# A change to a kernel

A Trainium2 kernel in raw Bass. Each change is traced through the code before it is run; then its result is given, and at the end why.

## The inputs

From the reference program:

~~~python
D_MODEL = 1024
BATCH = 1
SEQ = 256
DEPTH = 2
N_MIXERS = 2
N_RWKV = (DEPTH + N_MIXERS - 1) // N_MIXERS
N_NSA = DEPTH // N_MIXERS
N_VRES = N_RWKV - 1
NORM_EPS = 1e-6
MLP_HIDDEN = 4 * D_MODEL
RWKV_HEAD_DIM = 64
RWKV_HEADS = D_MODEL // RWKV_HEAD_DIM
RWKV_GN_EPS = 64e-5
LORA_DECAY = max(32, int(round(1.8 * D_MODEL ** 0.5 / 32)) * 32)
LORA_ICLR = max(32, int(round(1.8 * D_MODEL ** 0.5 / 32)) * 32)
LORA_VRES = max(32, int(round(1.3 * D_MODEL ** 0.5 / 32)) * 32)
LORA_GATE = max(32, int(round(0.6 * D_MODEL ** 0.8 / 32)) * 32)
NSA_HEAD_DIM = 64
NSA_HEADS = D_MODEL // NSA_HEAD_DIM
NSA_KV_HEADS = NSA_HEADS // 4
NSA_GROUP = NSA_HEADS // NSA_KV_HEADS
CMP_BLOCK = 32
CMP_STRIDE = 16
CMP_HIDDEN = 2 * NSA_HEAD_DIM
SLC_BLOCK = 64
N_SELECT = 16
WINDOW = 512
Q_BLOCK = 64
SEL_BIG = 1e9
NSA_Q_COLS = NSA_HEADS * NSA_HEAD_DIM
NSA_KV_COLS = NSA_KV_HEADS * NSA_HEAD_DIM
NSA_IN_COLS = NSA_Q_COLS + 6 * NSA_KV_COLS + 3 * NSA_HEADS
~~~

The reference program's inputs, by name, type and shape:

~~~text
x: float32 [1, 256, 1024]
mix_norm: float32 [2, 1024]
mlp_norm: float32 [2, 1024]
mlp_w1: float32 [2, 1024, 4096]
mlp_w2: float32 [2, 4096, 1024]
rwkv_mu: float32 [1, 6, 1024]
rwkv_w_in: float32 [1, 1024, 3072]
rwkv_w0: float32 [1, 1024]
rwkv_w1: float32 [1, 1024, 64]
rwkv_w2: float32 [1, 64, 1024]
rwkv_a0: float32 [1, 1024]
rwkv_a1: float32 [1, 1024, 64]
rwkv_a2: float32 [1, 64, 1024]
rwkv_v0: float32 [0, 1024]
rwkv_v1: float32 [0, 1024, 32]
rwkv_v2: float32 [0, 32, 1024]
rwkv_g1: float32 [1, 1024, 160]
rwkv_g2: float32 [1, 160, 1024]
rwkv_k_k: float32 [1, 1024]
rwkv_k_a: float32 [1, 1024]
rwkv_r_k: float32 [1, 16, 64]
rwkv_ln_w: float32 [1, 1024]
rwkv_ln_b: float32 [1, 1024]
rwkv_w_out: float32 [1, 1024, 1024]
nsa_w_in: float32 [1, 1024, 2608]
nsa_cmp_pe: float32 [1, 2, 32, 64]
nsa_cmp_w1: float32 [1, 2, 2048, 128]
nsa_cmp_w2: float32 [1, 2, 128, 64]
nsa_q_norm: float32 [1, 64]
nsa_k_norm: float32 [1, 3, 64]
nsa_w_out: float32 [1, 1024, 1024]
~~~

## The kernel

This version passes the check below. Parts that the changes do not touch are left out, as marked.

~~~python
import math
from contextlib import ExitStack
import concourse.bass as bass
import numpy as np
from concourse import mybir
P = 128
D = 1024
T = 256
FT = D // P
TT = T // P
HID = 4 * D
HT = HID // P
HD = 64
H = D // HD
# ... lines 15 to 20 stand in the diff
CB, CS = 32, 16
NB = T // CS - 1
NQ, NKV = D, HKV * HD
NG = 3 * H
EPS, GN_EPS = 1e-6, 64e-5
# ... lines 26 to 28 left out
FLOOR = -1e25
SLOPES = [2.0 ** (-8.0 * (h + 1) / H) for h in range(H)]
UE = 1024
RING = 4
GW = 256
# ... lines 34 to 53 stand in the diff
    dist = []
    for q in range(TT):
        d = (q * P + i)[:, None] - np.arange((q + 1) * P)[None, :]
        dist.append(np.where(d >= 0, d, FAR))
    cols["dist"] = np.concatenate(dist, 1)
    end = np.arange(16) * CS + CB - 1
    adc = np.empty((P, TT, H, 16))
    for q in range(TT):
        d = (q * P + i)[:, None] - end[None, :]
        d = np.where((d >= 0) & (np.arange(16) < NB)[None, :], d, FAR)
        for h in range(H):
            adc[:, q, h] = -SLOPES[h] * d
    cols["adc"] = adc.reshape(P, -1)
    cols["unit"] = np.eye(P)
    cols["shift"] = np.eye(P, k=1) - np.eye(P)
    cols["last"] = (i[:, None] == P - 1) & (np.arange(2)[None, :] == 0)
    at, off = {}, 0
    for n, v in cols.items():
        at[n] = (off, v.shape[1])
        off += v.shape[1]
    return np.concatenate([np.asarray(v, np.float32) for v in cols.values()], 1), at
# ... lines 75 to 82 stand in the diff
CONST_N = _o
def rwkv_nsa_trunk(nc, t, out):
    f32, r32 = mybir.dt.float32, mybir.dt.float32r
    ALU = mybir.AluOpType
    ACT = mybir.ActivationFunctionType
# ... lines 88 to 91 left out
    def place(name, shape, off=None, dt=f32):
        size = 4 * int(np.prod(shape[1:]))
        if off is None:
            off = base[0]
            base[0] = (off + size + 63) // 64 * 64
        return nc.alloc_sbuf_tensor_at(name, shape, dt, offset=off)
# ... lines 98 to 110 left out
    off = lambda n, b=0: blk + n * BLK + b
# ... lines 112 to 124 left out
    R, K, V = (place(n, [P, FT, T], off(4 + i)) for i, n in enumerate("RKV"))
# ... lines 126 to 139 left out
    sq2 = place("sq2", [P, FT, T], off(15))
    E1 = place("E1", [P, FT, T], off(15))
    E2 = CSm
    E3 = Sg
    kkr = place("kkr", [P, 2, C], misc + 4224)
    AR = place("AR", [P, FT, NCH, 2, C], off(7))
    BK = place("BK", [P, FT, NCH, 2, C], off(9))
# ... lines 147 to 162 stand in the diff
    XS = [place(f"XS{n}", [P, FT // 2, 2, C], misc + 128 + 2048 * n) for n in range(2)]
    STt = [place(f"STt{n}", [P, FT // 2, C], roots + 1024 * n) for n in range(2)]
    ST = [[place(f"ST{n}{b}", [P, FT // 2, C], misc + 4224 + 2048 * n + 1024 * b) for b in range(2)] for n in range(2)]
    spread = place("spread", [P, D], misc + 8320)
# ... lines 167 to 177 left out
    cw2 = place("cw2", [P, 2, 2, HD], off(14))
    gw = place("gw", [P, FT, NG], off(14, 1024))
    perow = place("perow", [2 * CB, 2, HD], off(14, 2560))
# ... lines 181 to 197 left out
    nrq = place("nrq", [P, TT, H], misc + 4224 + 128)
    qsl = place("qsl", [P, TT, 4], misc + 4224 + 256)
    slp = place("slp", [P, 4], misc + 4224 + 384)
    rqT = place("rqT", [H, T], misc + 5248)
    kct = place("kct", [P, 2, T], off(5, 4096))
    vblk = place("vblk", [P, HKV, 4 * HD], off(7))
    Sc = place("Sc", [P, TT, H, 32], off(8))
    PcT = place("PcT", [P, TT, HKV, P], off(8, 4096))
    csm = place("csm", [P, 4, TT, H], off(7, 4096))
# ... lines 207 to 213 left out
    ps = ctx.enter_context(nc.psum_tensor("ps", [P, 8, 512], f32))
    def cc(name, p0=0, p1=P):
        o, w = CONST_AT[name]
        return cst[p0:p1, o:o + w]
# ... lines 218 to 241 left out
    G0, EV0, n, ev = {}, {}, 0, {"act": 0, "dve": 0}
# ... lines 243 to 253 left out
    def sem(name):
        if name not in sems:
            sems[name] = ctx.enter_context(nc.semaphore(name))
        return sems[name]
    with ctx:
# ... lines 259 to 262 left out
        ev_act = sem("ev_act")
# ... lines 264 to 266 left out
        def _(sp):
# ... lines 268 to 271 left out
            def load(u, src):
                s = u % RING if isinstance(u, int) else None
                dst = raw[:, s, :].rearrange("p (k n) -> p k n", n=GW)
                if u >= RING:
                    sp.wait_ge(lo_ready, u - RING + 1)
                sp.dma_start(dst, src).then_inc(raw_in[s], 16)
# ... lines 278 to 299 left out
            def compress_piece(n):
                cs = sem("cmp_in")
                if n == 0:
                    sp.wait_ge(ev_dve, EV0["o0"] + 4)
                if n < 4:
                    a, b = n // 2, n % 2
                    src = t["nsa_cmp_w1"][0].rearrange("b (a l d) m -> a d b l m", a=2, l=CB // 2)[a]
                    sp.dma_start(cw1[64 * a:64 * a + 64, b, :, :], src[:, b, :, :]).then_inc(cs, 16)
# ... lines 308 to 340 left out
        def _(pe):
# ... lines 342 to 401 left out
            def hsel(k):
# ... lines 403 to 466 left out
            quarter_sums(6, lambda k: sq2[:, k, :], range(FT)).then_inc(sem("kk_pe"), 1)
            def between_v(g):
# ... lines 469 to 475 left out
                if g == 2:
                    pe.wait_ge(sem("rk"), 1)
                    pe.wait_ge(sem("kkn_used"), 1)
                    for j in range(4):
                        last = mm(ps[:, 4 + j, :], cc("pair"), t11[:, 2 * j:2 * j + 2, :], start=True, stop=True)
                    last.then_inc(sem("kk_pe"), 1)
            def b_k(c):
                b = 4 + 2 * (c % 2)
                for k in range(FT):
                    last = nc.tensor.transpose(ps[:, b + k // 4, (k % 4) * P:(k % 4 + 1) * P],
                                               BK[:, k, c, :, :], cc("ident"))
                last.then_inc(sem("bkT"), 1)
            def after_v(u):
                if u == 6:
                    pe.wait_ge(sem("bk_ready"), 2)
                    pe.wait_ge(sem("rk_copied"), 1)
# ... lines 492 to 506 stand in the diff
                for n in range(0, 8, 2):
                    k = half * FT // 2 + n // 2
                    if half:
                        pe.wait_ge(sem("g_masked"), n + 2)
                    for c in range(NCH):
                        for e in range(2):
# ... lines 513 to 593 stand in the diff
            def hk(half):
                for k_ in range(FT // 2):
                    for e in range(2):
                        k = half * FT // 2 + k_
                        yield k_, k, e, 2 * k_ + e, slice((2 * k + e) * HD, (2 * k + e + 1) * HD)
            def gn_mean(c):
# ... lines 600 to 603 left out
                mm(ps[:, 6, :], cc("center"), AR[:, :, c, 1, :], start=True, stop=True).then_inc(sem("mean_pe"), 1)
            def gn_var(c):
                pe.wait_ge(sem("y_sq"), c + 1)
                for k in range(FT):
                    last = mm(ps[0:H, 7, 0:C], hsel(k), YQ[:, k, :], start=(k == 0), stop=(k == FT - 1))
# ... lines 609 to 614 left out
            def xs_values(c):
                for half in range(2):
# ... lines 617 to 620 left out
                    for k_, k, e, hd, cols in hk(half):
                        last = mm(ps[at(e), 3 * half, k_ * C:(k_ + 1) * C], Gs[half][:, hd, c, 0:C], UV[:, c, cols],
# ... lines 623 to 625 left out
            def xs_state(c):
                for half in range(2):
                    pe.wait_ge(sem(f"st_ready{half}"), c)
                    for k_, k, e, hd, cols in hk(half):
                        last = mm(ps[at(e), 3 * half, k_ * C:(k_ + 1) * C], AR[at(e), k, c, 0, :],
                                  ST[half][(c - 1) % 2][at(e), k_, :], start=False, stop=True, skip_group_check=True)
# ... lines 632 to 684 left out
            def mlp_pe(n1, n2, hi, lo, x, i_norm):
# ... lines 686 to 692 left out
                with pe.Fori(1, 8) as i:
                    for g in range(2):
                        pe.wait_ge(ev_dve, i * 2 + (EV0[n1] + g - 1))
# ... lines 696 to 698 left out
                done = 0 if n1 == "a1" else 16
                with pe.Fori(0, 2) as i:
                    for g in range(2):
                        pe.wait_ge(ev_dve, i * 2 + (EV0[n2] + g - 1))
                        for j in range(8):
                            if g == 0:
                                pe.wait_ge(sem("hid_ready"), done + 2 * j + 2)
# ... lines 706 to 727 left out
            def between_q(g):
# ... lines 729 to 744 left out
                if g == 2:
                    pe.wait_ge(sem("kd_ready"), 4)
                    pe.wait_ge(sem("hid_rows"), 1)
                    nc.tensor.transpose(ps[:, 7, 0:P], ht[:, :], cc("ident")).then_inc(sem("rows_T"), 1)
# ... lines 749 to 756 left out
            def values(j):
                bank = 6 + j // 2
# ... lines 759 to 796 left out
            def weighted(n):
                j, q, b = items[n]
                g = n // 2
                bank = 6 + g % 2
# ... lines 801 to 820 left out
                    last = nc.tensor.transpose(ps[:, 7, j * P:(j + 1) * P], Sc[:, q, 4 * j:4 * j + 4, :], cc("ident"))
# ... lines 822 to 824 left out
            mm(ps[:, 4, 0:HKV * 16], cc("pair"), gu[:, 0, :], start=True, stop=True).then_inc(sem("nsa_pe"), 1)
# ... lines 826 to 836 left out
                last = nc.tensor.transpose(ps[0:H, 4, q * P:(q + 1) * P], nrq[:, q, :], cc("ident"))
# ... lines 838 to 863 left out
                    last = nc.tensor.transpose(ps[:, 5, q * T + n * P:q * T + (n + 1) * P], kct[:, n, q * P:(q + 1) * P], cc("ident"))
# ... lines 865 to 868 left out
            for n in range(1, len(items)):
# ... lines 870 to 878 left out
                if n == 1:
                    pe.wait_ge(ev_act, EV0["vv"] + 1)
                weighted(n - 1)
                if n == 1:
                    pe.wait_ge(ev_act, EV0["vv"] + 2)
# ... lines 884 to 889 left out
            for q in range(TT):
                for k in range(FT):
                    if q == 0 and k % 2 == 0:
                        pe.wait_ge(ev_dve, EV0["b2"] + k // 2 + 1)
# ... lines 894 to 897 left out
        def _(act):
# ... lines 899 to 906 left out
            def split(u):
# ... lines 908 to 911 left out
                A(whi[:, s, :], raw[:, s, :], ACT.Copy).then_inc(hi_ready, 1)
# ... lines 913 to 915 left out
            def evac8(name, dst, after_first=None):
                for g in range(4):
                    act.wait_ge(unit_used, U0[name] + 2 * g + 2)
                    A(dst[:, 2 * g:2 * g + 2, :], ps[:, 2 * (g % 2):2 * (g % 2) + 2, 0:T], ACT.Copy).then_inc(ev_act, 1)
# ... lines 920 to 931 left out
            def gain_upper(i, name, res, m):
                act.wait_ge(ev_dve, EV0[res] + m + 1)
                for k in (2 * m, 2 * m + 1):
                    A(xh[0][:, k, :], h[:, k, :], ACT.Copy, scale=pv(name, k)).then_inc(sem("xh_part"), 1)
# ... lines 936 to 944 left out
            def upper(x, b, n):
                act.wait_ge(sem("mix_ready"), MIX0[x] + n + 1)
                A(xh[b][:, 2 * n:2 * n + 2, :], mixd[b][:, 2 * n:2 * n + 2, :], ACT.Copy).then_inc(sem("xh_ready"), 1)
# ... lines 948 to 964 left out
            def evac_of(name, dst, g):
                act.wait_ge(unit_used, U0[name] + 2 * g + 2)
                A(dst[:, 2 * g:2 * g + 2, :], ps[:, 2 * (g % 2):2 * (g % 2) + 2, 0:T], ACT.Copy).then_inc(ev_act, 1)
# ... lines 968 to 983 left out
            A(hwa[LD:LD + LI, :], ps[LD:LD + LI, 6, 0:T], ACT.Copy).then_inc(sem("lora_act"), 1)
            ahead(U0["k"] + 1)
            for n in range(4):
                upper("v", 0, n)
# ... lines 988 to 1005 left out
            A(sq2[:, :, :], KK[:, :, :], ACT.Square).then_inc(sem("kksq"), 1)
# ... lines 1007 to 1013 left out
            evac_of("v", V, 0)
            ahead(U0["v"])
            ahead(U0["v"] + 1)
            for g in range(4):
                act.wait_ge(sem("up_pe"), FT + g + 1)
                b = 4 + 2 * (g % 2)
                A(Gt[:, 2 * g:2 * g + 2, :], ps[:, b:b + 2, 0:T], ACT.Copy).then_inc(sem("up_out"), 1)
# ... lines 1021 to 1023 left out
            A(E2[:, :, :], CSm[:, :, :], ACT.Exp, scale=DECAY).then_inc(sem("e2_ready"), 1)
            evac_of("v", V, 1)
            ahead(U0["v"] + 2)
            A(E3[:, :, :], Sg[:, :, :], ACT.Exp, scale=-DECAY).then_inc(sem("e3_ready"), 1)
            ahead(U0["v"] + 3)
# ... lines 1029 to 1061 stand in the diff
                act.wait_ge(sem("mean_pe"), c + 1)
                A(YQ[:, :, :], quarter(ps[:, 6, :]), ACT.Square).then_inc(sem("y_sq"), 1)
                if c:
                    act.wait_ge(sem("y_scaled"), c)
                A(YC[:, :, :], quarter(ps[:, 6, :]), ACT.Copy).then_inc(sem("yc"), 1)
            def gn_sqrt(c):
                act.wait_ge(sem("var_pe"), c + 1)
                A(rst[:, C:2 * C], ps[0:H, 7, 0:C], ACT.Sqrt, bias=tiny[0:H, 1:2], scale=1.0 / HD).then_inc(sem("y_std"), 1)
            def gn_upper(c):
# ... lines 1071 to 1074 left out
                A(yh[:, :, c * C:(c + 1) * C], YF[c % 2][:, :, :], ACT.Copy).then_inc(sem("yh_ready"), 1)
            for c in range(NCH):
                for half in range(2):
# ... lines 1078 to 1080 left out
                    A(XS[half][0:HD, :, 0, :], quarter(ps[0:HD, 3 * half, 0:GW]), ACT.Copy).then_inc(sem(f"x_even{half}"), 1)
# ... lines 1082 to 1084 left out
                A(UV[0:HD, c, 0:512], ps[0:HD, 1, :], ACT.Copy).then_inc(sem("u_sb0"), 1)
# ... lines 1086 to 1088 left out
                for half in range(2):
                    act.wait_ge(sem(f"y_pe{half}"), c + 1)
                    A(AR[:, half * 4:half * 4 + 4, c, 1, :], quarter(ps[:, 3 * half + 2, 0:GW]), ACT.Copy)\
# ... lines 1092 to 1105 left out
            def mlp_act(n1, n2, i_norm, base_, after):
                def split_of(i, gg, j):
# ... lines 1108 to 1110 left out
                    A(whi[:, 2 * gg + j, :], raw[:, 2 * gg + j, :], ACT.Copy).then_inc(hi_ready, 1)
                def square(i, gg):
                    act.wait_ge(ev_dve, i * 2 + (EV0[n1] + gg + 1))
# ... lines 1114 to 1144 left out
            act.wait_ge(ev_dve, EV0["ks"] + 2)
# ... lines 1146 to 1152 left out
            A(qkr[:, 2, :], ps[:, 7, 0:C], ACT.Sqrt, bias=tiny[:, 0:1], scale=1.0 / HD).then_inc(sem("k_root"), 1)
            act.wait_ge(sem("gelu_in"), 1)
            A(gt[:, :], gt[:, :], ACT.Sigmoid, scale=GELU_A).then_inc(sem("gelu_sig"), 1)
            def square_q(half):
                part = slice(4 * half, 4 * half + 4)
                act.wait_ge(ev_dve, EV0["q"] + 2 * half + 2)
# ... lines 1159 to 1161 left out
            for b in range(2):
                for e in range(2):
                    act.wait_ge(sem("kd_ready"), 2 * b + e + 1)
                    own, other = (slice(HD * x, HD * x + HD) for x in (e, 1 - e))
                    view = kd[:, b, :, :].rearrange("p (m a) t -> p m a t", a=2)
                    A(view[other, :, e, :], view[own, :, e, :], ACT.Copy).then_inc(sem("kd_copied"), 1)
# ... lines 1168 to 1174 left out
            for a in range(4):
                o = vblk[32 * a:32 * a + 32, :, a * HD:(a + 1) * HD]
                i_ = ps[32 * a:32 * a + 32, 5, 128:128 + HKV * HD].rearrange("p (j n) -> p j n", n=HD)
                A(o, i_, ACT.Copy).then_inc(sem("vblk_r"), 1)
            act.wait_ge(sem("nsa_pe"), NSA_PE["kc"])
            A(gu[:, 1, :], ps[:, 4, 0:HKV * 16], ACT.Sqrt, bias=tiny[:, 0:1], scale=1.0 / HD).then_inc(sem("kcrs"), 1)
# ... lines 1181 to 1184 left out
            A(rqT[:, :], ps[0:H, 4, 0:T], ACT.Copy, scale=-1.0).then_inc(sem("rqT_ready"), 1)
            def values(b):
# ... lines 1187 to 1190 left out
                A(vt[:, b, 1, :], ps[:, 6 + b, GW:2 * GW], ACT.Copy, scale=ri[:, T + 1:T + 2]).then_inc(ev_act, 1)
            def compressed_copy(q):
                act.wait_ge(sem("nsa_pe"), NSA_PE[f"pct{q}"])
                A(PcT[:, q, :, :].rearrange("p j n -> p (j n)"), ps[:, 7, :], ACT.Copy).then_inc(sem("pct_r"), 1)
# ... lines 1195 to 1206 left out
            def pt_copy(n):
# ... lines 1208 to 1211 left out
                A(PT[:, n % 2, :, 0:q + 1, :].rearrange("p i s t -> p s i t"),
                  ps[:, 4:5 + q, :].rearrange("p s (i t) -> p s i t", t=P), ACT.Copy).then_inc(sem("pt_read"), 1)
            def out_upper(g):
                j, q = g // 2, g % 2
                act.wait_ge(sem("pv_pe"), 2 * g + 2)
                A(xh[1][:, 2 * j:2 * j + 2, q * P:(q + 1) * P], ps[:, 6 + g % 2, 0:2 * P].rearrange("p (m t) -> p m t", t=P),
                  ACT.Copy).then_inc(sem("att_upper"), 1)
            for n in range(len(items) + 2):
# ... lines 1220 to 1223 left out
                if n == 1:
                    act.wait_ge(sem("nsa_pe"), NSA_PE["kct"])
                    A(kct[:, :, :], ps[:, 5, :].rearrange("p (n t) -> p n t", t=T), ACT.Copy).then_inc(sem("kct_copied"), 1)
# ... lines 1227 to 1249 left out
        def _(dve):
# ... lines 1251 to 1267 left out
            v.memset(tiny[:, 3:4], HD * EPS).then_inc(sem("eps_set"), 1)
# ... lines 1269 to 1282 left out
            def lower(x, b, n):
# ... lines 1284 to 1287 left out
            def add_residual(res, g):
                v.tensor_tensor(h[:, 2 * g:2 * g + 2, :], h[:, 2 * g:2 * g + 2, :],
                                ps[:, 2 * (g % 2):2 * (g % 2) + 2, 0:T], ALU.add).then_inc(ev_dve, 1)
# ... lines 1291 to 1355 left out
            dve.wait_ge(ev_act, EV0["k"] + 4)
# ... lines 1357 to 1360 left out
                step(v.tensor_tensor_scan(CSm[:, k, :], cc("chunk"), Sg[:, k, :], 0.0, ALU.mult, ALU.add))
# ... lines 1362 to 1373 left out
            step(v.scalar_tensor_tensor(K[:, :, :], t11[:, :, :], 1.0, K[:, :, :], ALU.add, ALU.mult))
# ... lines 1375 to 1384 left out
            step(v.tensor_tensor(arv(AR, 1), ch(R), ch(E1), ALU.mult))
            step(v.tensor_copy(PC[:, :, :], E1[:, :, :].rearrange("p k (c n) -> p k c n", n=C)[:, :, :, C - 1]))
            dve.wait_ge(sem("e2_ready"), 1)
            step(v.tensor_tensor(arv(BK, 1), ch(K), ch(E2), ALU.mult))
# ... lines 1389 to 1391 left out
            dve.sem_inc(sem("ar_ready"), 1)
# ... lines 1393 to 1400 left out
            v.tensor_tensor(arv(BK, 0), ch(Ai), ch(E2), ALU.mult).then_inc(sem("bk_ready"), 1)
            dve.wait_ge(sem("e3_ready"), 1)
            step(v.scalar_tensor_tensor(arv(AR, 0), ch(KK), -1.0, ch(E3), ALU.mult, ALU.mult))
            settle()
# ... lines 1405 to 1468 stand in the diff
                dve.wait_ge(sem("y_std"), c + 1)
                v.reciprocal(rst[:, 0:C], rst[:, C:2 * C]).then_inc(sem("y_rstd"), 1)
            def gn_scale(c):
                dve.wait_ge(sem("rstd_pe"), c + 1)
# ... lines 1473 to 1478 left out
            for c in range(NCH):
                for half in range(2):
# ... lines 1481 to 1483 left out
                    v.tensor_copy(XS[half][HD:P, :, 1, :], ps[HD:P, 3 * half, 0:GW].rearrange("p (k n) -> p k n", n=C))\
# ... lines 1485 to 1488 left out
                v.tensor_copy(UV[0:HD, c, 512:1024], ps[0:HD, 4, :]).then_inc(sem("u_sb1"), 1)
                if c < NCH - 1:
                    for half in range(2):
                        dve.wait_ge(sem(f"s_pe{half}"), c + 1)
                        s_in = ps[:, 3 * half, 0:GW].rearrange("p (k n) -> p k n", n=C)
                        pc = PC[:, half * 4:half * 4 + 4, c:c + 1].broadcast_to([P, FT // 2, C])
                        if c:
                            step(v.tensor_tensor(STt[half][:, :, :], s_in, ST[half][(c - 1) % 2][:, :, :], ALU.add))
# ... lines 1497 to 1505 left out
            def late(c):
                return YF[c % 2][:, :, :], slice(c * C, (c + 1) * C)
# ... lines 1508 to 1517 left out
            v.tensor_tensor(y, y, t11[:, :, tok], ALU.add).then_inc(sem("y_last"), 1)
# ... lines 1519 to 1529 left out
            v.tensor_tensor(y, y, t11[:, :, tok], ALU.add).then_inc(sem("y_last"), 1)
            late_lower(NCH - 1)
            def residual(name, i, gain, x):
                for g in range(4):
                    dve.wait_ge(unit_used, U0[name] + 2 * g + 2)
                    dve.wait_ge(ev_dve, EV0[name] + g)
# ... lines 1536 to 1548 left out
            def mlp_dve(n1, n2, base_, after):
                def turn(i, gg):
# ... lines 1551 to 1553 left out
                    dve.wait_ge(ev_dve, i * 2 + (EV0[n1] + gg + 1))
# ... lines 1555 to 1565 left out
                for g in range(4):
# ... lines 1567 to 1573 left out
                    dve.wait_ge(ev_dve, EV0[n2] + g)
# ... lines 1575 to 1584 left out
            def scaled(name, g, dst):
                dve.wait_ge(unit_used, U0[name] + 2 * g + 2)
                v.tensor_tensor(dst, ps[:, 2 * (g % 2):2 * (g % 2) + 2, 0:T], normal(2), ALU.mult).then_inc(ev_dve, 1)
# ... lines 1588 to 1605 left out
            dve.wait_ge(ev_dve, EV0["kc"] + 2)
            for b in range(2):
                for j in range(HKV):
                    e, m = j % 2, j // 2
                    for half in range(2):
                        src = kv[HD * e:HD * e + HD, b, m, CS * half:CS * half + CS * NB].rearrange("p (n l) -> p l n", l=CS)
# ... lines 1612 to 1636 left out
            for b in range(2):
                for e in range(2):
                    src = slice(HD * e, HD * e + HD)
# ... lines 1640 to 1732 left out
            def coefficient(n):
                j, q, b = items[n]
                hs = slice(4 * j, 4 * j + 4)
# ... lines 1736 to 1740 left out
            def out_lower(g):
                j, q = g // 2, g % 2
                part = (slice(None), slice(2 * j, 2 * j + 2), slice(q * P, (q + 1) * P))
# ... lines 1744 to 1770 left out
            mlp_dve("b1", "b2", 16, None)
        @block.gpsimd
        def _(pool):
            g = nc.gpsimd
# ... lines 1775 to 1796 stand in the diff
            g.memset(UV[0:HD, :, :], 0.0).then_inc(sem("u_zero"), 1)
            def wide(name):
                return par[:, pcol[name]:pcol[name] + FT].unsqueeze(2).broadcast_to([P, FT, T])
            fold = sem("gate_folded")
            g.tensor_tensor(t11[:, :, :], t11[:, :, :], wide("ln_b"), ALU.add).then_inc(fold, 1)
# ... lines 1802 to 1806 left out
            for c in range(NCH - 2):
                pool.wait_ge(sem("y_scaled"), c + 1)
                tok = slice(c * C, (c + 1) * C)
# ... lines 1810 to 1812 left out
                g.tensor_tensor(y, y, t11[:, :, tok], ALU.add).then_inc(sem("y_gated"), 1)
# ... lines 1814 to 1821 left out
            for n, (q, b) in enumerate([(q, b) for _ in range(HKV) for q in range(TT) for b in range(2)]):
# ... lines 1823 to 1826 left out
                g.tensor_tensor(x, x, cof[:, q, b, 4 * j:4 * j + 4].unsqueeze(2).broadcast_to([P, 4, w]), ALU.mult)\
# ... lines 1828 to 1831 left out
_VECTORS = ["mix_norm", "mlp_norm", "rwkv_mu", "rwkv_w0", "rwkv_a0", "rwkv_k_k", "rwkv_k_a", "rwkv_r_k", "rwkv_ln_w", "rwkv_ln_b"]
_HEAD_VECTORS = ["nsa_q_norm", "nsa_k_norm"]
def kernel(**inputs):
# ... lines 1835 to 1842 left out
    rows = [np.asarray(inputs[name]).reshape(-1, P) for name in _VECTORS]
    rows += [np.tile(np.asarray(inputs[name]).reshape(-1, HD), (1, 2)) for name in _HEAD_VECTORS]
# ... lines 1845 to 1847 left out
    consts, at = constants()
    assert at == CONST_AT and consts.shape[1] == CONST_N
    arrays["in_consts"] = consts
    aps["consts"] = nc.dram_tensor("in_consts", consts.shape, mybir.dt.float32, kind="ExternalInput").ap()
# ... lines 1852 to 1859 left out
~~~

## The check

Each version is built for the chip and then run in the instruction-level simulator with its race detector on. The run must end, and the outputs must be finite and agree with the reference within bounds. A version can fail by a data race, a semaphore race, a deadlock, NaN or inf, wrong values, a read of memory that it has not written, or a refusal by the build. The simulator fills memory that was never written with NaN and refuses most reads of bytes that still belong to an earlier tile. The race detector takes semaphore waits and drains, with what follows from them, as order. Queue order serves between TensorE's matmuls and transposes, except in the row-tile case below; on another engine it does not order a compute instruction's write after an earlier compute instruction's read, whatever the distance. It also counts as data races, when nothing orders them, two engines on one PSUM bank and 32-partition quadrant, reads included; two matmuls from different row tiles of one tiling mode into one bank and quadrant; and two Pool instructions in which different Q7 cores both read or both write the same 16 partitions, the cores being counted from each operand's start partition. A wait on an engine's compute instruction covers its earlier compute instructions. Most reads of SBUF or PSUM bytes last written under another tensor's name are refused, padding included.

## Change 1, to the kernel above

~~~diff
--- before.py
+++ after.py
@@ -15,6 +15,7 @@
 C = 64
 NCH = T // C
 SUB = 16
+Q = 32
 LD, LI, LG = 64, 64, 160
 HKV = 4
 GRP = H // HKV
@@ -34,20 +35,20 @@
 def constants():
     i = np.arange(P)
     s = (i % C)[:, None]
-    t = np.arange(C)[None, :]
-    same = (s // SUB) == (t // SUB)
-    same32 = (s // (2 * SUB)) == (t // (2 * SUB))
     tt = np.arange(C)[None, :]
+    r = (i % Q)[:, None]
+    j = np.arange(Q)[None, :]
+    same = (r // SUB) == (j // SUB)
     cols = {
         "ident": np.eye(P),
         "mean": np.full((P, P), 1.0 / D),
         "pair": (i[:, None] // HD) == (i[None, :] // HD),
         "center": np.eye(P) - ((i[:, None] // HD) == (i[None, :] // HD)) / HD,
         "gmask": np.concatenate([s < tt, s <= tt], 1),
-        "lmask16": (s > t) & same,
-        "lmask32": (s > t) & ~same & same32,
-        "lmask64": (s > t) & ~same32,
-        "eye64": s == t,
+        "lmask16": (r > j) & same,
+        "umask16": (r < j) & same,
+        "lmask32": (r > j) & ~same,
+        "eye32": r == j,
         "hsel": np.arange(3 * H - 2)[None, :] == (H - 2 + i // HD)[:, None],
         "chunk": np.broadcast_to(np.arange(T)[None, :] % C != 0, (P, T)),
     }
@@ -75,8 +76,8 @@
 CONST_AT = {}
 CONST_N = 0
 _o = 0
-for _n, _w in (("ident", P), ("mean", P), ("pair", P), ("center", P), ("gmask", 2 * C), ("lmask16", C), ("lmask32", C),
-               ("lmask64", C), ("eye64", C), ("hsel", 3 * H - 2), ("chunk", T),
+for _n, _w in (("ident", P), ("mean", P), ("pair", P), ("center", P), ("gmask", 2 * C), ("lmask16", Q), ("umask16", Q),
+               ("lmask32", Q), ("eye32", Q), ("hsel", 3 * H - 2), ("chunk", T),
                ("dist", P * TT * (TT + 1) // 2), ("adc", TT * H * 16), ("unit", P), ("shift", P), ("last", 2)):
     CONST_AT[_n] = (_o, _w)
     _o += _w
@@ -147,16 +148,17 @@
     UV = place("UV", [P, NCH, D], off(4))
     BKT = place("BKT", [P, NCH, D], off(0))
     Gs = [place(f"Gs{n}", [P, FT, NCH, 2 * C], off([14, 12][n])) for n in range(2)]
-    NP_ = 8
-    NPAIR = FT * NCH // NP_ // 2
-    DP = [place(f"DP{n}", [P, NP_, 2, C], off(12 + n)) for n in range(2)]
-    LT = [place(f"LT{n}", [P, NP_, C], off(12 + n, 4096)) for n in range(2)]
-    E32 = [place(f"E32{n}", [P, NP_, C], off(14 + n)) for n in range(2)]
-    E64 = [place(f"E64{n}", [P, NP_, C], off(14 + n, 4096)) for n in range(2)]
-    INV = {"L": 1, "sq1": 2, "sq2": 3, "add2": 4, "sq3": 5, "add3": 6, "add4": 7, "m32a": 8, "m32b": 9,
-           "m64a": 10, "m64b": 11}
-    NINV, NDVE, NACT, NPOOL = 11, 13, 5, 2
-    Lr = [place(f"Lr{n}", [P, NP_, C], off(6, 2048 * n)) for n in range(2)]
+    NP_ = FT * NCH // 2
+    DP = [place(f"DP{n}", [P, 2, NP_, Q], off(12 + n)) for n in range(2)]
+    LT = [place(f"LT{n}", [P, NP_, Q], off(12 + n, 4096)) for n in range(2)]
+    E32 = [place(f"E32{n}", [P, NP_, Q], off(14 + n)) for n in range(2)]
+    Lr = [place(f"Lr{n}", [P, NP_, Q], off(14 + n, 2048)) for n in range(2)]
+    F64 = [place(f"F64{n}", [P, NP_, Q], off(14 + n, 4096)) for n in range(2)]
+    INV = {"L": 1, "U": 2, "F": 3, "sq1": 4, "sq2": 5, "add2": 6, "sq3": 7, "add3": 8, "add4": 9, "m32a": 10, "m32b": 11,
+           "m64a": 12, "m64b": 13}
+    INV_ACT = {"L": 1, "F": 2, "sq1": 3, "sq2": 4, "m32a": 5, "own": 7, "m64a": 8, "m64b": 9}
+    INV_DVE = {"lower": 1, "upper": 2, "first": 3, "sq1T": 4, "sq2T": 5, "add2": 6, "sq3T": 7, "add3": 8, "add4": 9, "add4T": 10,
+               "m32b": 11, "m32bT": 12, "own": 14, "m64b": 15}
     Rinv = place("Rinv", [P, FT * NCH, C], off(3))
     PC = place("PC", [P, FT, NCH], misc)
     rst = place("rst", [H, 2 * C], off(1, 6144))
@@ -492,15 +494,6 @@
                     b_k(0)
                     b_k(1)
             linear8("v", xh[0], xl[0], "v", between_v, after_unit=after_v)
-            pe.wait_ge(ev_act, EV0["v"] + 4)
-            for q in range(TT):
-                for k in range(FT):
-                    last = nc.tensor.transpose(ps[:, 2 * q + k // 4, (k % 4) * P:(k % 4 + 1) * P],
-                                               V[:, k, q * P:(q + 1) * P], cc("ident"))
-                last.then_inc(sem("vT"), 1)
-            pe.wait_ge(sem("bkt_act"), 1)
-            b_k(2)
-            pe.wait_ge(sem("ar_ready"), 2)
             def at(e):
                 return slice(HD * e, HD * e + HD)
             def g_products(half):
@@ -513,81 +506,98 @@
                             last = mm(ps[:, n + e, c * P:(c + 1) * P], BK[at(e), k, c, :, :], AR[at(e), k, c, :, :],
                                       start=True, stop=True)
                     last.then_inc(sem("g_done"), 1)
-            def inv_bank(s, pair, name):
-                return 4 * s + (NINV * pair + INV[name] - 1) % 4
-            def lower_products(s, pair):
-                p0 = (2 * pair + s) * NP_
-                bank = inv_bank(s, pair, "L")
+            def inv_bank(s, name):
+                return 4 * (1 - s) + (INV[name] + 2 * s - 1) % 4
+            def quad(n):
+                return slice(Q * n, Q * n + Q)
+            def inv_inputs(s, name):
+                bank = inv_bank(s, name)
                 for p in range(NP_):
-                    k, c = (p0 + p) // NCH, p % NCH
+                    k, c = (s * NP_ + p) // NCH, p % NCH
                     for e in range(2):
-                        last = mm(ps[at(e), bank, p * C:(p + 1) * C], AR[at(e), k, c, 0, :], BK[at(e), k, c, 0, :],
-                                  start=True, stop=True)
+                        a, b = AR[at(e), k, c, 0, :], BK[at(e), k, c, 0, :]
+                        if name == "F":
+                            last = mm(ps[quad(2 * e + 1), bank, p * Q:(p + 1) * Q], a[:, quad(1)], b[:, quad(0)], start=True, stop=True)
+                            continue
+                        for r in range(2):
+                            lhs, rhs = (a, b) if name == "L" else (b, a)
+                            last = mm(ps[quad(2 * e + r), bank, p * Q:(p + 1) * Q], lhs[:, quad(r)], rhs[:, quad(r)],
+                                      start=True, stop=True)
                 last.then_inc(sem(f"inv_pe{s}"), 1)
-            def times(s, pair, name, lhs, which):
-                bank = inv_bank(s, pair, name)
+            def times(s, name, lhs, which, moves=((0, 0), (1, 1), (2, 2), (3, 3))):
+                bank = inv_bank(s, name)
                 for p in range(NP_):
-                    for e in range(2):
-                        last = mm(ps[at(e), bank, p * C:(p + 1) * C], lhs[s][at(e), p, :], DP[s][at(e), p, which, :],
+                    for n, m in moves:
+                        last = mm(ps[quad(m), bank, p * Q:(p + 1) * Q], lhs[s][quad(n), p, :], DP[s][quad(n), which, p, :],
                                   start=True, stop=True)
                 last.then_inc(sem(f"inv_pe{s}"), 1)
             def idle_products(bank, count):
                 for n in range(count):
                     mm(ps[:, bank, 0:T], cc("ident"), cc("chunk"), start=True, stop=True)
+            def dve_did(s, name):
+                pe.wait_ge(sem(f"inv_dve{s}"), INV_DVE[name])
+            def act_did(s, name):
+                pe.wait_ge(sem(f"inv_act{s}"), INV_ACT[name])
+            pe.wait_ge(sem("ar_ready"), 2)
+            pe.wait_ge(sem("bkt_act"), 1)
+            pe.wait_ge(sem("bkt_dve"), 1)
+            for name in ("L", "U", "F"):
+                inv_inputs(0, name)
+            pe.wait_ge(ev_act, EV0["v"] + 4)
+            for q in range(TT):
+                for k in range(FT):
+                    last = nc.tensor.transpose(ps[:, 2 * q + k // 4, (k % 4) * P:(k % 4 + 1) * P],
+                                               V[:, k, q * P:(q + 1) * P], cc("ident"))
+                last.then_inc(sem("vT"), 1)
+            dve_did(0, "upper")
+            times(0, "sq1", LT, 0)
+            pe.wait_ge(sem("v_copied"), 2)
+            for k in range(FT):
+                last = nc.tensor.transpose(ps[:, k // 4, (k % 4) * P:(k % 4 + 1) * P], BK[:, k, 2, :, :], cc("ident"))
+            last.then_inc(sem("bkT"), 1)
+            pe.wait_ge(sem("bkt_dve"), 3)
+            inv_inputs(1, "L")
+            inv_inputs(1, "U")
+            pe.wait_ge(sem("bkt_act"), 2)
+            inv_inputs(1, "F")
             both = range(2)
-            for pair in range(NPAIR):
-                def dve_did(s, n):
-                    pe.wait_ge(sem(f"inv_dve{s}"), NDVE * pair + n)
-                def act_did(s, n):
-                    pe.wait_ge(sem(f"inv_act{s}"), NACT * pair + n)
-                def pool_did(s, n):
-                    pe.wait_ge(sem(f"inv_pool{s}"), NPOOL * pair + n)
-                for s in both:
-                    if pair:
-                        act_did(s, 0)
-                    elif s == 0:
-                        pe.wait_ge(sem("v_copied"), 2)
-                    else:
-                        pe.wait_ge(sem("bkt_act"), 2)
-                        pe.wait_ge(sem("bkt_dve"), 3)
-                    lower_products(s, pair)
-                for s in both:
-                    idle_products(inv_bank(s, pair, "sq1"), 4)
-                    dve_did(s, 3)
-                    times(s, pair, "sq1", LT, 0)
-                for s in both:
-                    act_did(s, 2)
-                    dve_did(s, 4)
-                    times(s, pair, "sq2", LT, 0)
-                    times(s, pair, "add2", LT, 1)
-                for s in both:
-                    act_did(s, 3)
-                    dve_did(s, 5)
-                    times(s, pair, "sq3", LT, 0)
-                    dve_did(s, 6)
-                    times(s, pair, "add3", LT, 1)
-                for s in both:
-                    dve_did(s, 8)
-                    times(s, pair, "add4", LT, 1)
-                for s in both:
-                    dve_did(s, 9)
-                    pool_did(s, 1)
-                    times(s, pair, "m32a", E32, 1)
-                for s in both:
-                    act_did(s, 4)
-                    dve_did(s, 10)
-                    times(s, pair, "m32b", LT, 0)
-                for s in both:
-                    dve_did(s, 11)
-                    pool_did(s, 2)
-                    times(s, pair, "m64a", E64, 1)
-                for s in both:
-                    act_did(s, 5)
-                    dve_did(s, 12)
-                    times(s, pair, "m64b", LT, 0)
-            idle_products(inv_bank(0, NPAIR - 1, "m64a"), 5)
-            for s in range(2):
-                pe.wait_ge(sem(f"inv_dve{s}"), NDVE * NPAIR)
+            for s in both:
+                if s:
+                    dve_did(s, "upper")
+                    times(s, "sq1", LT, 0)
+                act_did(s, "sq1")
+                dve_did(s, "sq1T")
+                times(s, "sq2", LT, 0)
+                times(s, "add2", LT, 1)
+            for s in both:
+                act_did(s, "sq2")
+                dve_did(s, "sq2T")
+                times(s, "sq3", LT, 0)
+                dve_did(s, "add2")
+                times(s, "add3", LT, 1)
+            for s in both:
+                dve_did(s, "add3")
+                times(s, "add4", LT, 1)
+            for s in both:
+                dve_did(s, "add4")
+                pe.wait_ge(sem(f"inv_pool{s}"), 1)
+                times(s, "m32a", E32, 1)
+            for s in both:
+                act_did(s, "m32a")
+                dve_did(s, "add4T")
+                times(s, "m32b", LT, 0)
+            for s in both:
+                dve_did(s, "m32b")
+                times(s, "m64a", F64, 1, ((1, 0), (3, 2)))
+            for s in both:
+                act_did(s, "m64a")
+                dve_did(s, "m32bT")
+                times(s, "m64b", LT, 0, ((0, 0), (2, 2)))
+            idle_products(inv_bank(1, "m64a"), 4)
+            for s in both:
+                act_did(s, "m64b")
+                dve_did(s, "m64b")
+            pe.wait_ge(sem("rinv_zero"), 2)
             g_products(0)
             g_products(1)
             pe.wait_ge(sem("u_zero"), 1)
@@ -1029,33 +1039,42 @@
             evac_of("v", V, 2)
             act.wait_ge(sem("kk_pe"), KK_PE["rk_sum"])
             A(t11[:, :, :].rearrange("p (b k) t -> p b (k t)", b=4), ps[:, 4:8, :], ACT.Copy).then_inc(sem("rk_copied"), 1)
-            def bkt_copy(c):
+            def bkt_copy(c, bank):
                 act.wait_ge(sem("bkT"), c + 1)
-                A(BKT[:, c, :].rearrange("p (b n) -> p b n", b=2), ps[:, 4:6, :], ACT.Copy).then_inc(sem("bkt_act"), 1)
+                A(BKT[:, c, :].rearrange("p (b n) -> p b n", b=2), ps[:, bank:bank + 2, :], ACT.Copy).then_inc(sem("bkt_act"), 1)
+            def inv_copy(s, name, dst, rows=slice(0, P)):
+                act.wait_ge(sem(f"inv_pe{s}"), INV[name])
+                bank = 4 * (1 - s) + (INV[name] + 2 * s - 1) % 4
+                A(dst, ps[rows, bank, :].rearrange("p (k n) -> p k n", n=Q), ACT.Copy).then_inc(sem(f"inv_act{s}"), 1)
             act.wait_ge(sem("ar_ready"), 2)
             act.wait_ge(sem("bk_ready"), 2)
-            bkt_copy(0)
+            bkt_copy(0, 4)
             evac_of("v", V, 3)
+            inv_copy(0, "L", Lr[0][:, :, :])
+            inv_copy(0, "F", F64[0][:, :, :])
             act.wait_ge(sem("rk_done"), 1)
             act.wait_ge(sem("vT"), 1)
             for c in range(2):
                 A(UV[HD:P, c, :].rearrange("p (b n) -> p b n", b=2), ps[HD * c:HD * c + HD, 0:2, :],
                   ACT.Copy).then_inc(sem("v_copied"), 1)
-            bkt_copy(2)
-            def inv_copy(s, pair, name, dst):
-                act.wait_ge(sem(f"inv_pe{s}"), NINV * pair + INV[name])
-                bank = 4 * s + (NINV * pair + INV[name] - 1) % 4
-                A(dst, ps[:, bank, :].rearrange("p (k n) -> p k n", n=C), ACT.Copy).then_inc(sem(f"inv_act{s}"), 1)
-            for pair in range(NPAIR):
+            inv_copy(0, "sq1", DP[0][:, 0, :, :])
+            bkt_copy(2, 0)
+            inv_copy(1, "L", Lr[1][:, :, :])
+            inv_copy(1, "F", F64[1][:, :, :])
+            inv_copy(1, "sq1", DP[1][:, 0, :, :])
+            for name in ("sq2", "m32a"):
                 for s in range(2):
-                    if pair:
-                        act.wait_ge(sem(f"inv_pool{s}"), NPOOL * pair)
-                    else:
-                        act.wait_ge(sem("bonus"), 1)
-                    inv_copy(s, pair, "L", Lr[s][:, :, :])
-                for name in ("sq1", "sq2", "m32a", "m64a"):
-                    for s in range(2):
-                        inv_copy(s, pair, name, DP[s][:, :, 0, :])
+                    inv_copy(s, name, DP[s][:, 0, :, :])
+            for s in range(2):
+                act.wait_ge(sem(f"inv_dve{s}"), INV_DVE["m32b"])
+                pairs_ = slice(s * NP_, (s + 1) * NP_)
+                for e in range(2):
+                    rows = slice(HD * e, HD * e + Q)
+                    A(Rinv[rows, pairs_, 0:Q], DP[s][rows, 1, :, :], ACT.Copy).then_inc(sem(f"inv_act{s}"), 1)
+                inv_copy(s, "m64a", DP[s][:, 0, :, :])
+            for s in range(2):
+                inv_copy(s, "m64b", Rinv[0:Q, s * NP_:(s + 1) * NP_, Q:C], slice(0, Q))
+            act.wait_ge(sem("bonus"), 1)
             def quarter(src):
                 return src.rearrange("p (k n) -> p k n", n=C)
             def gn_square(c):
@@ -1405,64 +1424,71 @@
             dve.sem_inc(sem("ar_ready"), 1)
             dve.wait_ge(sem("bkT"), 2)
             v.tensor_copy(BKT[:, 1, :].rearrange("p (b n) -> p b n", b=2), ps[:, 6:8, :]).then_inc(sem("bkt_dve"), 1)
+            def inv_out(s, name, rows=slice(0, P)):
+                dve.wait_ge(sem(f"inv_pe{s}"), INV[name])
+                bank = 4 * (1 - s) + (INV[name] + 2 * s - 1) % 4
+                return ps[rows, bank, :].rearrange("p (k n) -> p k n", n=Q)
+            def each(name):
+                return cc(name).unsqueeze(1).broadcast_to([P, NP_, Q])
+            def after(s, name):
+                dve.wait_ge(sem(f"inv_dve{s}"), INV_DVE[name])
+            def after_act(s, name):
+                dve.wait_ge(sem(f"inv_act{s}"), INV_ACT[name])
+            def inv_first(s):
+                done, power, prod = sem(f"inv_dve{s}"), DP[s][:, 0, :, :], DP[s][:, 1, :, :]
+                v.tensor_tensor(LT[s][:, :, :], inv_out(s, "L"), each("lmask16"), ALU.mult).then_inc(done, 1)
+                v.tensor_tensor(power, inv_out(s, "U"), each("umask16"), ALU.mult).then_inc(done, 1)
+                after(s, "upper")
+                v.tensor_tensor(prod, power, each("eye32"), ALU.add).then_inc(done, 1)
+            def add_to_product(s, name):
+                v.tensor_tensor(DP[s][:, 1, :, :], DP[s][:, 1, :, :], inv_out(s, name), ALU.add).then_inc(sem(f"inv_dve{s}"), 1)
+            def turn_over(s, src):
+                v.transpose(LT[s][:, :, :], src).then_inc(sem(f"inv_dve{s}"), 1)
+            inv_first(0)
             dve.wait_ge(sem("vT"), 2)
             for n in range(2):
                 v.tensor_copy(UV[HD:P, 2 + n, :].rearrange("p (b n) -> p b n", b=2),
                               ps[HD * n:HD * n + HD, 2:4, :]).then_inc(sem("bkt_dve"), 1)
+            after_act(0, "sq1")
+            turn_over(0, DP[0][:, 0, :, :])
+            inv_first(1)
+            after_act(1, "sq1")
+            turn_over(1, DP[1][:, 0, :, :])
+            for s in range(2):
+                dve.wait_ge(sem(f"inv_pe{s}"), INV["add2"])
+                after_act(s, "sq2")
+                turn_over(s, DP[s][:, 0, :, :])
+                after(s, "first")
+                add_to_product(s, "add2")
+            for s in range(2):
+                dve.wait_ge(sem(f"inv_pe{s}"), INV["add3"])
+                turn_over(s, inv_out(s, "sq3"))
+                after(s, "add2")
+                add_to_product(s, "add3")
+            for s in range(2):
+                after(s, "add3")
+                add_to_product(s, "add4")
+                after(s, "add4")
+                turn_over(s, DP[s][:, 1, :, :])
+            for s in range(2):
+                add_to_product(s, "m32b")
+                after(s, "m32b")
+                turn_over(s, DP[s][:, 1, :, :])
+                for e in range(2):
+                    rows = slice(HD * e + Q, HD * e + 2 * Q)
+                    v.tensor_copy(Rinv[rows, s * NP_:(s + 1) * NP_, Q:C], DP[s][rows, 1, :, :]).then_inc(sem(f"inv_dve{s}"), 1)
+            for s in range(2):
+                rows = slice(HD, HD + Q)
+                v.tensor_copy(Rinv[rows, s * NP_:(s + 1) * NP_, Q:C], inv_out(s, "m64b", rows)).then_inc(sem(f"inv_dve{s}"), 1)
             def mask_g(half):
                 for n in range(8):
                     dve.wait_ge(sem("g_done"), 4 * half + n // 2 + 1)
                     if n == 0 and half == 0:
                         for s in range(2):
-                            dve.wait_ge(sem(f"inv_pool{s}"), NPOOL * NPAIR)
+                            dve.wait_ge(sem(f"inv_pool{s}"), 1)
                     v.tensor_tensor(Gs[half][:, n, :, :], ps[:, n, :].rearrange("p (c n) -> p c n", c=NCH),
                                     cc("gmask").unsqueeze(1).broadcast_to([P, NCH, 2 * C]), ALU.mult)\
                         .then_inc(sem("g_masked"), 1)
-            def inv_out(s, pair, name):
-                dve.wait_ge(sem(f"inv_pe{s}"), NINV * pair + INV[name])
-                bank = 4 * s + (NINV * pair + INV[name] - 1) % 4
-                return ps[:, bank, :].rearrange("p (k n) -> p k n", n=C)
-            for pair in range(NPAIR):
-                def after(s, n):
-                    dve.wait_ge(sem(f"inv_dve{s}"), NDVE * pair + n)
-                def after_act(s, n):
-                    dve.wait_ge(sem(f"inv_act{s}"), NACT * pair + n)
-                def add_to_product(s, dst, name):
-                    v.tensor_tensor(dst, DP[s][:, :, 1, :], inv_out(s, pair, name), ALU.add).then_inc(sem(f"inv_dve{s}"), 1)
-                def turn_over(s, src):
-                    v.transpose(LT[s][:, :, :], src).then_inc(sem(f"inv_dve{s}"), 1)
-                for s in range(2):
-                    done, power, prod = sem(f"inv_dve{s}"), DP[s][:, :, 0, :], DP[s][:, :, 1, :]
-                    after_act(s, 1)
-                    v.tensor_tensor(LT[s][:, :, :], Lr[s][:, :, :], cc("lmask16").unsqueeze(1).broadcast_to([P, NP_, C]),
-                                    ALU.mult).then_inc(done, 1)
-                    after(s, 1)
-                    v.transpose(power, LT[s][:, :, :]).then_inc(done, 1)
-                    after(s, 2)
-                    v.tensor_tensor(prod, power, cc("eye64").unsqueeze(1).broadcast_to([P, NP_, C]), ALU.add).then_inc(done, 1)
-                for s in range(2):
-                    after_act(s, 2)
-                    turn_over(s, DP[s][:, :, 0, :])
-                for s in range(2):
-                    after_act(s, 3)
-                    dve.wait_ge(sem(f"inv_pe{s}"), NINV * pair + INV["add2"])
-                    turn_over(s, DP[s][:, :, 0, :])
-                    add_to_product(s, DP[s][:, :, 1, :], "add2")
-                for s in range(2):
-                    dve.wait_ge(sem(f"inv_pe{s}"), NINV * pair + INV["add3"])
-                    turn_over(s, inv_out(s, pair, "sq3"))
-                    add_to_product(s, DP[s][:, :, 1, :], "add3")
-                for s in range(2):
-                    add_to_product(s, DP[s][:, :, 1, :], "add4")
-                    after(s, 9)
-                    turn_over(s, DP[s][:, :, 1, :])
-                for s in range(2):
-                    add_to_product(s, DP[s][:, :, 1, :], "m32b")
-                    after(s, 11)
-                    turn_over(s, DP[s][:, :, 1, :])
-                for s in range(2):
-                    p0 = (2 * pair + s) * NP_
-                    add_to_product(s, Rinv[:, p0:p0 + NP_, :], "m64b")
             mask_g(0)
             mask_g(1)
             def gn_rstd(c):
@@ -1775,22 +1801,19 @@
             g.memset(lup_g1[:, :], 0.0).then_inc(sem("g_zero"), 1)
             g.memset(hg1[:, :], 0.0).then_inc(sem("g_zero"), 1)
             pool.wait_ge(sem("bk_ready"), 2)
+            pool.wait_ge(sem("ar_ready"), 2)
+            for e in range(2):
+                g.memset(Rinv[HD * e + Q:HD * e + 2 * Q, :, 0:Q], 0.0).then_inc(sem("rinv_zero"), 1)
+            pool.wait_ge(sem("rinv_zero"), 2)
             pool.wait_ge(sem("rk_copied"), 1)
             pool.wait_ge(ev_act, EV0["v"] + 4)
             g.tensor_tensor(t11[:, :, :], t11[:, :, :], V[:, :, :], ALU.mult).then_inc(sem("bonus"), 1)
             pool.wait_ge(sem("bonus"), 1)
-            pool.wait_ge(sem("ar_ready"), 2)
-            for pair in range(NPAIR):
-                for s in range(2):
-                    pool.wait_ge(sem(f"inv_act{s}"), NACT * pair + 1)
-                    if pair:
-                        pool.wait_ge(sem(f"inv_pe{s}"), NINV * pair)
-                    for dst, name in ((E32[s], "lmask32"), (E64[s], "lmask64")):
-                        g.tensor_tensor(dst[:, :, :], Lr[s][:, :, :], cc(name).unsqueeze(1).broadcast_to([P, NP_, C]), ALU.mult)\
-                            .then_inc(sem(f"inv_pool{s}"), 1)
+            for s in range(2):
+                pool.wait_ge(sem(f"inv_act{s}"), INV_ACT["L"])
+                g.tensor_tensor(E32[s][:, :, :], Lr[s][:, :, :], cc("lmask32").unsqueeze(1).broadcast_to([P, NP_, Q]), ALU.mult)\
+                    .then_inc(sem(f"inv_pool{s}"), 1)
             pool.wait_ge(sem("rk_done"), 1)
-            for s in range(2):
-                pool.wait_ge(sem(f"inv_pool{s}"), NPOOL * NPAIR)
             for half in range(2):
                 g.memset(XS[half][:, :, :, :], 0.0).then_inc(sem("zeroed"), 1)
             pool.wait_ge(sem("zeroed"), 2)
~~~

### Trace

**1. Hunks in order.**
- Constants: `Q = 32`; masks become [P, 32]: `lmask16`, `umask16`, `lmask32`, `eye32`. `lmask64` goes.
- Buffers: `NP_` = 8·4/2 = 16. `DP` is [P,2,16,32]; `LT`, `E32`, `Lr`, `F64` are [P,16,32]. `Lr` moves from off(6) to off(14+n, 2048). Step tables `INV_ACT`, `INV_DVE` appear.
- PE: one inversion round over 32-row quadrants, new `inv_bank`, V transposes moved after the first inputs, BK chunk 2 transposed into banks 0-1, moved waits.
- Act: `bkt_copy(c, bank)`, copies of L, F, sq1, sq2, m32a, m64a, m64b, and pieces of `Rinv`.
- DVE: `inv_first` takes L and U from PSUM; transposes, adds, `Rinv` pieces.
- Pool: `rinv_zero` memsets, one `E32` product per s; the last `inv_pool` waits go.

**2. Mask widths.** The `CONST_AT` widths Q match the 32-column arrays `(r > j) & same` and its siblings. The order lmask16, umask16, lmask32, eye32 is the same in the dict and the tuple, so the offsets agree.

**3. Space.** `DP` is 2·16·32·4 = 4096 B, and `LT` at +4096 takes 2048 B. In slots 14 and 15, `E32` covers 0..2047, `Lr` 2048..4095 and `F64` 4096..6143. There is no overlap among them. The earlier owners of slots 3 and 14 stand in left-out lines. For slot 15, `E1` is last read by the printed DVE steps before the second `ar_ready`, and Act waits `ar_ready` 2 before its `Lr` and `F64` copies.

**4. Banks.** For s=0, 4 + (INV-1)%4 gives L 4, U 5, F 6, sq1 7, sq2 4, add2 5, sq3 6, add3 7, add4 4, m32a 5, m32b 6, m64a 7, m64b 4. For s=1, (INV+1)%4 gives L 2, U 3, F 0, sq1 1, sq2 2, and so on. A product region is 16·32·4 = 2048 B, one bank.

**5. First PE writes to banks 4-7.** Do they meet readers of `b_k(0)` and `b_k(1)`? `pe.wait_ge(sem("bkt_act"), 1)` and `pe.wait_ge(sem("bkt_dve"), 1)` stand before `inv_inputs(0, ...)`, and those are the copies out of banks 4:6 and 6:8. Closed.

**6. Banks 0-3.** V transposes follow `ev_act` v+4. BK chunk 2 goes to banks 0-1 after `v_copied` 2. L and U of s=1 go to banks 2 and 3 after `bkt_dve` 3 (one BKT copy plus two UV copies). F goes to bank 0 after `bkt_act` 2. Each earlier reader is waited for.

**7. Who reads bank 4 after L of s=0?** Act runs `inv_copy(0, "L", Lr[0][:, :, :])`: it waits `inv_pe0` >= 1 and reads `ps[rows, 4, :]` on all 128 partitions. DVE runs `v.tensor_tensor(LT[s][:, :, :], inv_out(s, "L"), each("lmask16"), ALU.mult)`: it also waits `inv_pe0` >= 1 and reads bank 4 on all 128 partitions.

Is one ordered after the other? Act's preceding waits are `ar_ready` 2, `bk_ready` 2, `bkT` 1 and the v evacuation's `unit_used`. None is an `inv_dve0` value. DVE's preceding waits are `bkT` 2 and `inv_pe0` 1; its wait on `inv_act0` first comes at `after_act(0, "sq1")`, later in the stream. PE adds no link: it signals L once and both engines go. The previous code let Act alone read L, and DVE worked from `Lr` after `after_act(s, 1)`. That wait went with the removed block.

The Trainium skill's PSUM page says two engines on one bank and quadrant at once collide, ScalarE read with VectorE read included, and the check counts reads. Nothing orders these two. This is a PSUM bank conflict.

**8. The same for s=1.** L is in bank 2. Act's `inv_copy(1, "L", ...)` and DVE's `inv_first(1)` both wait only `inv_pe1` >= 1. Act's intervening waits are `inv_pe0` 4 and `bkT` 3. Since PE reaches `inv_inputs(1, "L")` after `bkt_dve` 3, DVE's UV copies are ordered, but not its later read of L. The conflict repeats. U has only DVE as reader and F only Act.

**9. Can Act overwrite `DP[:,0]` while DVE still reads it?** `inv_first` increments lower 1, upper 2, then `v.tensor_tensor(prod, power, each("eye32"), ALU.add)` reads `DP[s][:, 0]` and raises 3. PE waits only `dve_did(0, "upper")`, value 2, then runs sq1. Act's `inv_copy(0, "sq1", DP[0][:, 0, :, :])` waits `inv_pe0` 4. That chain covers `inv_dve0` 2, not 3. The removed code had `dve_did(s, 3)` there. So the read by "first" and Act's write to the same bytes are unordered: a second race, on SBUF. In time the 64 matmuls of sq1 would normally outlast the add, so values would likely survive, but no semaphore gives the order. For s=1, `dve_did(s, "upper")` leaves the same hole.

**10. Later rounds, s=0.** sq2 goes to bank 4 after `act_did("sq1")` = 3 (Act's L copy is earlier) and `sq1T` = 4 on DVE. `turn_over` rewrites `LT` after Act saw sq1, so PE's read is done. add2 in bank 5 follows the same DVE wait. sq3 in bank 6 follows F's Act copy. `add4T` rewrites `LT` after `inv_pe` reached add4. m64a in bank 7 follows the add3 reader through `m32b`. These close.

**11. Counts.** INV_ACT runs L, F, sq1, sq2, m32a = 5, two `Rinv` copies = 7, m64a 8, m64b 9. INV_DVE runs to m32bT 12, two copies 14, m64b 15. PE makes 13 increments per s. All match, and no circular wait appears: PE's input products need only steps already issued by Act and DVE.

**12. Pool.** `rinv_zero` reaches 2 and PE waits it before `g_products`. The quarter [32:64, 0:32] and its twin at 96 are zeroed; the other quarters are written by Act and DVE. The memsets start at partitions 32 and 96 and are followed by `pool.wait_ge(sem("rinv_zero"), 2)` before operations from partition 0. `E32` waits `INV_ACT["L"]`. Pool touches no PSUM.

**13. Weighing.** The waits appear satisfiable and the arithmetic looks coherent. Two unordered pairs remain. Act and DVE both read the L bank (4, then 2) behind the same PE count, which is met first and holds on every schedule as a missing order. The `DP[:,0]` read against Act's sq1 write follows. The forecast is a data race, most likely the PSUM bank conflict on L.

Verdict before the run: it fails with a data race (chance of passing: 4 in 100).

### Result

The version failed with a data race.

~~~text
PsumBankConflict: PSUM bank conflict (core 0): Activation READ(ps) and the earlier DVE READ(ps) both use PSUM bank 4, partitions 0-31, and nothing orders them: the earlier instruction is DVE instruction #129 and engine Activation is only synchronized with DVE instructions through #128.
Prior Instruction I-7655 : DVE TensorTensor wait:S[inv_pe0]>=1 out=[dt.float32@LT0_101_set:[[512, 128], [1, 512]]] in=[dt.float32@ps_set+2048:[[4096, 128], [1, 512]], dt.float32@cst_53_set+640:[[1966, 128], [0, 16], [1, 32]]] op=AluOpType.mult  update:S[inv_dve0]++1
Current Instruction I-6531 : ACT Activation wait:S[inv_pe0]>=1 out=[dt.float32@Lr0_105_set:[[512, 128], [1, 512]]] in=[dt.float32@ps_set+2048:[[4096, 128], [1, 512]], 0, 1, 0] func=ActivationFunctionType.Copy  update:S[inv_act0]++1
~~~

## Trying a fix

Step 7 found this: Activation I-6531 and DVE I-7655 both read bank 4 behind `inv_pe0` >= 1, and Activation has DVE only through #128, not #129. Act needs `inv_dve` "lower" before each L copy. Steps 8 and 9 name the twin and the "upper" holes, mended too.

~~~diff
--- before.py
+++ after.py
@@ -550,5 +550,5 @@
                                                V[:, k, q * P:(q + 1) * P], cc("ident"))
                 last.then_inc(sem("vT"), 1)
-            dve_did(0, "upper")
+            dve_did(0, "first")
             times(0, "sq1", LT, 0)
             pe.wait_ge(sem("v_copied"), 2)
@@ -564,5 +564,5 @@
             for s in both:
                 if s:
-                    dve_did(s, "upper")
+                    dve_did(s, "first")
                     times(s, "sq1", LT, 0)
                 act_did(s, "sq1")
@@ -1051,4 +1051,5 @@
             bkt_copy(0, 4)
             evac_of("v", V, 3)
+            act.wait_ge(sem("inv_dve0"), INV_DVE["lower"])
             inv_copy(0, "L", Lr[0][:, :, :])
             inv_copy(0, "F", F64[0][:, :, :])
@@ -1060,4 +1061,5 @@
             inv_copy(0, "sq1", DP[0][:, 0, :, :])
             bkt_copy(2, 0)
+            act.wait_ge(sem("inv_dve1"), INV_DVE["lower"])
             inv_copy(1, "L", Lr[1][:, :, :])
             inv_copy(1, "F", F64[1][:, :, :])
~~~

Act now reads L only after DVE has read it, and sq1 starts after "first", so Act's write to `DP[:,0]` follows that read. DVE's "lower" needs no Act step that comes after the L copy, so no cycle forms, and no count changes. The remaining risk is a hidden conflict over slots 3, 12 and 14, whose earlier owners stand partly in left-out lines. A pass is likelier than not. Chance of passing: 78 in 100.

The patched version passed the check.

The pass bears out both kinds of wait together; no run tested the L waits or the `"first"` waits alone, and the patched version was not run on a chip. The patch cures the faults by real order. It gives up the overlap of the sq1 products with the "first" add; a wait on Act for "first" before each sq1 copy into `DP` would keep it by the code. The forecast's doubt over slots 3, 12 and 14 rested on left-out lines.

## Why change 1 failed

The deciding rule is in the check: two engines on one bank and 32-partition quadrant count as a data race when nothing orders them, two reads included; the Trainium skill's PSUM page says that two engines there at once collide, two reads included. Before the change DVE took L from `Lr` behind `after_act(s, 1)`, so only Act read the bank. That page measured such reads, ScalarE with VectorE, as raising an error and mostly returning wrong data, so a chip run could be harmed whenever the two overlap.

The trace in hindsight. The forecast was right, and step 7 decided it.

Step 8 is false where it says "Act's intervening waits are `inv_pe0` 4 and `bkT` 3". Between its L reads Act also waits for `inv_pe0` 3, `rk_done` 1 and `vT` 1. None of them covers DVE's read of bank 2, so its finding stands.

Step 9's hole, the read of `DP[:, 0]` against Act's sq1 write, did not show in the failing run, whose message reports only one fault. The code bears it out, and the two `"first"` waits close it in the patched version. The pass agrees with steps 10 to 12 on counts, banks and the absence of a deadlock. Step 3's view of slots 3 and 14 was left open by left-out lines.

To carry over. When a masked read that went through an SBUF copy is changed to read PSUM directly, list every engine that now reads or writes that bank and, for each pair on one 32-partition quadrant, find the waits or drains that order the two. When a PE wait is lowered from one count to an earlier one, check which later reads the old count protected from an overwrite.
